# A change to a kernel

A Trainium2 kernel in Tile. Each change is traced through the code before it is run; then its result is given, and at the end why.

## The inputs

From the reference program:

~~~python
D_MODEL = 1024
BATCH = 1
SEQ = 512
DEPTH = 2
DEC_BATCH = 1
DEC_SEQ = 32
PAST_LEN = 1024
CHUNK = 64
N_A_LAYERS = DEPTH // 2
N_B_LAYERS = DEPTH - N_A_LAYERS
PLE_DIM = 256
D_FF = 2816
NORM_EPS = 1e-6
SSM_EXPAND = 2
D_INNER = SSM_EXPAND * D_MODEL
SSM_HEAD_DIM = 64
SSM_HEADS = D_INNER // SSM_HEAD_DIM
SSM_GROUPS = 4
SSM_HEADS_PER_GROUP = SSM_HEADS // SSM_GROUPS
D_STATE = 128
CONV_W = 4
CONV_DIM = D_INNER + 2 * SSM_GROUPS * D_STATE
IN_DIM = D_INNER + CONV_DIM + SSM_HEADS
SSD_CHUNK = CHUNK
SB_HEAD_DIM = 64
SB_HEADS = D_MODEL // SB_HEAD_DIM
SB_KV_HEADS = 4
SB_Q_PER_KV = SB_HEADS // SB_KV_HEADS
Q_BLOCK = 128
kernel_name = "yoco_mamba2_stickbreak_stream_step"
~~~

The reference program's inputs, by name, type and shape:

~~~text
x_prompt: float32 [1, 512, 1024]
x_sample: float32 [1, 32, 1024]
p_prompt: float32 [2, 1, 512, 256]
p_sample: float32 [2, 1, 32, 256]
state_ssm: float32 [1, 1, 32, 64, 128]
state_conv: float32 [1, 1, 3, 3072]
cache_k: float32 [1, 1024, 4, 64]
cache_v: float32 [1, 1024, 4, 64]
ffn_norm: float32 [2, 2, 1024]
ffn_w_gate: float32 [2, 2, 1024, 2816]
ffn_w_up: float32 [2, 2, 1024, 2816]
ffn_w_down: float32 [2, 2, 2816, 1024]
mix_norm: float32 [2, 1024]
ssm_w_in: float32 [1, 1024, 5152]
ssm_conv_w: float32 [1, 4, 3072]
ssm_conv_b: float32 [1, 3072]
ssm_dt_bias: float32 [1, 32]
ssm_a_log: float32 [1, 32]
ssm_d: float32 [1, 32]
ssm_norm: float32 [1, 2048]
ssm_w_out: float32 [1, 2048, 1024]
kv_norm: float32 [1024]
w_k: float32 [1024, 256]
w_v: float32 [1024, 256]
sb_w_q: float32 [1, 1024, 1024]
sb_w_o: float32 [1, 1024, 1024]
ple_norm: float32 [2, 1024]
ple_w_gate: float32 [2, 1024, 1024]
ple_w_proj: float32 [2, 256, 1024]
final_norm: float32 [1024]
~~~

## The kernel

This version passes the check below. Parts that the changes do not touch are left out, as marked.

~~~python
import concourse.bass as bass
import concourse.tile as tile
from concourse import mybir
F32 = mybir.dt.float32
F32R = mybir.dt.float32r
BF16 = mybir.dt.bfloat16
AF = mybir.ActivationFunctionType
ALU = mybir.AluOpType
P = 128
D = 1024
KC = D // P
TP = 512
TS = 32
T = TP + TS
H = T // 2
FF = 2816
NF = FF // P
GROUPS = ((0, 8), (8, 16), (16, 22))
NG = 4
NCH = 4
W = 547
SOFF = 515
# ... lines 23 to 33 stand in the diff
        pool = ctx.enter_context(tc.tile_pool(name="pool", bufs=1))
        def halves(ap):
            return ap.rearrange("p (a b) -> p a b", a=2)
        xg = {}
        def open_xg():
            xg["st"] = ExitStack()
            xg["pool"] = xg["st"].enter_context(tc.tile_pool(name="xg", bufs=1, side="right", reuse_waits="tile"))
        open_xg()
        ctx.callback(lambda: xg["st"].close())
        gains = const.tile([P, 10, KC], F32, name="gains")
        nc.sync.dma_start(gains, io["gains"])
        x = [pool.tile([P, T], F32, tag=f"x{c}", name=f"x{c}") for c in range(KC)]
        vecs = const.tile([P, 24 * 4 + 24 + 16 + 16 + 2], F32, name="vecs")
        nc.scalar.dma_start(vecs, io["vecs"])
# ... lines 48 to 54 left out
        nc.scalar.dma_start(hist, io["hist"])
        ones = const.tile([P, P], F32, name="ones")
        V.memset(ones, 1.0)
        epsb = const.tile([P, 1], F32, name="epsb")
        V.memset(epsb, EPS)
        ident = const.tile([P, P], F32, name="ident")
        G.affine_select(out=ident, in_=ones, compare_op=ALU.is_equal, fill=0.0, base=0, pattern=[[-1, P]], channel_multiplier=1)
        upper = const.tile([P, P], F32, name="upper")
        G.affine_select(out=upper, in_=ones, compare_op=ALU.is_ge, fill=0.0, base=0, pattern=[[1, P]], channel_multiplier=-1)
        identb = const.tile([P, P], BF16, name="identb")
        V.tensor_copy(identb, ident)
        def fetch_w(ap, n):
            raw = pool.tile([P, 1024], F32, tag="wraw", name="wraw", bufs=2)
            nc.sync.dma_start(raw[:, :n], ap)
            return raw
        def load_w(ap, n, eng=None, raw=None):
            if raw is None:
                raw = fetch_w(ap, n)
            hi = pool.tile([P, 1024], F32R, tag="whi", name="whi", bufs=2)
            S.activation(hi[:, :n], raw[:, :n], AF.Copy)
# ... lines 75 to 80 stand in the diff
            for k, (xh, xl) in enumerate(xs):
                wh = hi[:, off + k * P:off + (k + 1) * P]
                wl = lo[:, off + k * P:off + (k + 1) * P]
# ... lines 84 to 90 stand in the diff
            V.tensor_tensor(out=dst_lo, in0=src, in1=dst_hi.bitcast(F32), op=ALU.subtract)
        early = []
        for c in range(KC):
            if c in (0, 2):
                early.append(fetch_w(io["wgu"][0, 0, c // 2], 1024))
            nc.sync.dma_start(x[c], io["x"][:, c, :])
        class Norm:
            def __init__(self, name, ring=None, share=None):
                self.g = NORMS[name]
                self.name = name
                self.ring = ring
                self.share = share
                self.parts = [None] * KC
                self.acc = None
            def chunk(self, c):
                if self.ring is None:
                    h = xg["pool"].tile([P, T], F32R, tag=f"xh{c}", name=f"xh{c}")
                    l = xg["pool"].tile([P, T], F32R, tag=f"xl{c}", name=f"xl{c}")
                else:
                    h, l = self.ring()
                if self.share is None:
                    tag = "sq" if self.acc is not None else "acc"
                    sq = pool.tile([P, T], F32, tag=tag, name=tag, bufs=2 if tag == "sq" else 1)
                    S.activation(sq, x[c], AF.Square)
                    if self.acc is None:
                        self.acc = sq
                    else:
                        G.tensor_tensor(out=self.acc, in0=self.acc, in1=sq, op=ALU.add)
                gp = gains[:, self.g, c:c + 1]
                S.activation(h, x[c], AF.Identity, scale=gp)
                V.scalar_tensor_tensor(out=l, in0=x[c], scalar=gp, in1=h.bitcast(F32), op0=ALU.mult, op1=ALU.subtract)
                self.parts[c] = (h, l)
            def scale(self, psum):
                if self.share is not None:
                    self.r = self.share.r
                else:
                    self.r = rsqrt_of(psum, [self.acc], D)
                return self.r
        def rsqrt_of(psum, accs, n, tag="r"):
# ... lines 130 to 140 stand in the diff
            V.scalar_tensor_tensor(out=r, in0=m, scalar=1.5, in1=y, op0=ALU.add, op1=ALU.mult)
            return r
        def ffn(i, norm, after, psum, tmp, ring):
            r = None
            for lo_f, hi_f in GROUPS:
                hs = []
                for f in range(lo_f, hi_f):
                    wg = load_w(io["wgu"][i, f, 0], 1024, raw=early.pop(0) if early else None)
                    wu = load_w(io["wgu"][i, f, 1], 1024, raw=early.pop(0) if early else None)
                    pg = psum()
                    product(pg, wg, norm.parts)
                    if r is None:
                        r = norm.scale(psum)
                    pu = psum()
                    product(pu, wu, norm.parts)
                    rv = halves(r[:, :])
                    t = tmp.tile([P, T], F32, tag="ft", name="ft", bufs=2)
                    V.tensor_tensor(out=halves(t[:, :]), in0=pg[:, :, :H], in1=rv, op=ALU.mult)
                    S.activation(t, t, AF.Silu)
                    u = tmp.tile([P, T], F32, tag="fu", name="fu", bufs=2)
                    V.tensor_tensor(out=halves(u[:, :]), in0=pu[:, :, :H], in1=rv, op=ALU.mult)
                    G.tensor_tensor(out=u, in0=u, in1=t, op=ALU.mult)
                    h, l = ring()
                    split(h, l, u)
                    hs.append((h, l))
# ... lines 166 to 181 left out
        def ple(i, norm, after, psum, tmp):
            ps_in = ple_inputs(i, tmp)
            prj = tmp.tile([P, KC, T], F32, tag="plp", name="plp")
            for m in range(KC):
                if m % 4 == 0:
                    wp = load_w(io["wple"][i, m // 4], 1024)
                pp = psum()
# ... lines 189 to 203 left out
        def mamba(norm, after):
            with tc.tile_pool(name="mt", bufs=1, reuse_waits="tile") as tmp, \
                    tc.tile_pool(name="mp", bufs=2, space=bass.MemoryType.PSUM, reuse_waits="tile") as pm, \
                    tc.tile_pool(name="ma", bufs=4, space=bass.MemoryType.PSUM, reuse_waits="tile") as pa, \
                    tc.tile_pool(name="md", bufs=1, space=bass.MemoryType.DRAM) as pd:
                def psum():
                    return pm.tile([P, 2, 512], F32, tag="mm", name="mm")
# ... lines 211 to 301 left out
                def ssd(g, o):
                    y = tmp.tile([P, 4, T], F32, tag="y", name="y", bufs=1)
                    state = None
                    for c, (off, n) in enumerate(chunks):
# ... lines 306 to 333 left out
                            state = tmp.tile([P, 8, 64], F32, tag="st", name="st", bufs=3)
# ... lines 335 to 356 left out
                        new = tmp.tile([P, 8, 64], F32, tag="st", name="st", bufs=3)
# ... lines 358 to 369 left out
                def gnorm(g, y, z):
                    accs = []
                    for t in range(4):
# ... lines 373 to 378 left out
                        else:
                            accs = [sq]
                    rg = rsqrt_of(psum, accs, 512, tag="rg")
                    parts = []
# ... lines 383 to 390 left out
                def out_proj(g, parts):
                    for m in range(KC):
                        if m % 2 == 0:
                            wgt = load_w(io["wout"][g, m // 2], 1024)
# ... lines 395 to 401 left out
                for g in range(NG):
# ... lines 403 to 405 left out
                    if waiting is not None:
# ... lines 407 to 410 left out
        def keys(norm, psum, tmp, kvp):
            kT, vT, vtok, kk, kl = [], [], [], [], []
            r = None
            for a in range(2):
                for which, lst in ((0, kT), (1, vT)):
                    wgt = load_w(io["wkv"][which, a], 1024)
# ... lines 417 to 421 left out
                    V.tensor_tensor(out=halves(t[:, :]), in0=ps[:, :, :H], in1=halves(r[:, :]), op=ALU.mult)
                    nc.scalar.dma_start(io["kv_out"][which, a], t)
                    lst.append(t)
            for a in range(2):
                both = []
                low = kvp.tile([P, TP], F32R, name=f"kl{a}")
                for b in range(2):
                    own, other = slice(64 * b, 64 * b + 64), slice(64 - 64 * b, 128 - 64 * b)
                    t = kvp.tile([P, TP], F32R, name=f"kk{a}{b}")
                    S.activation(t[own, :], kT[a][own, :TP], AF.Copy)
                    V.tensor_tensor(out=low[own, :], in0=kT[a][own, :TP], in1=t[own, :].bitcast(F32), op=ALU.subtract)
                    S.activation(t[other, :], kT[a][own, :TP], AF.Copy)
                    both.append(t)
                kk.append(both)
                kl.append(low)
            for blk in range(5):
                n = P if blk < 4 else TS
                ps = psum()
                for a in range(2):
                    TE.transpose(ps[:n, 0, a * P:(a + 1) * P], vT[a][:, blk * P:blk * P + n], ident)
                t = kvp.tile([P, 256], F32, name=f"vt{blk}")
                V.tensor_copy(t[:n, :], ps[:n, 0, :256])
                vtok.append(t)
            return kT, kk, kl, vtok
        def attention(norm, after, kT, kk, kl, vtok):
# ... lines 447 to 480 stand in the diff
                    tri = tmp.tile([P, P], F32, name="tri")
                    G.affine_select(out=tri, in_=ones, compare_op=ALU.is_ge, fill=0.0, base=0, pattern=[[-1, P]], channel_multiplier=1)
                    V.tensor_scalar(ntri, tri, -1.0, None, op0=ALU.mult)
                    V.tensor_scalar(nones, ones, -1.0, None, op0=ALU.mult)
# ... lines 485 to 621 stand in the diff
            pp = st.enter_context(tc.tile_pool(name="fp", bufs=4, space=bass.MemoryType.PSUM, reuse_waits="tile"))
            def psum():
                return pp.tile([P, 2, 512], F32, tag="mm", name="mm")
            def ring():
                return (tmp.tile([P, T], F32R, tag="hh", name="hh", bufs=12),
                        tmp.tile([P, T], F32R, tag="hl", name="hl", bufs=12))
            return st, psum, tmp, ring
        n00 = Norm("f00")
        for c in range(KC):
            n00.chunk(c)
        st, psum, tmp, ring = phase()
        nm0 = Norm("m0")
        ffn(0, n00, nm0.chunk, psum, tmp, ring)
        st.close()
        n01 = Norm("f01")
        mamba(nm0, n01.chunk)
        kvp = ctx.enter_context(tc.tile_pool(name="kvp", bufs=1, reuse_waits="tile"))
        st, psum, tmp, ring = phase()
        np0 = Norm("p0", ring=ring)
        ffn(1, n01, np0.chunk, psum, tmp, ring)
        nkv = Norm("kv")
        ple(0, np0, nkv.chunk, psum, tmp)
        kvs = keys(nkv, psum, tmp, kvp)
        n10 = Norm("f10", share=nkv)
        for c in range(KC):
# ... lines 647 to 652 left out
        st, psum, tmp, ring = phase()
# ... lines 654 to 656 left out
        def last(c):
# ... lines 658 to 663 left out
                V.tensor_tensor(out=fin["acc"], in0=fin["acc"], in1=sq, op=ALU.add)
# ... lines 665 to 671 left out
def kernel(**inputs):
# ... lines 673 to 679 left out
    def rows(v):
# ... lines 681 to 707 left out
    wq = g["sb_w_q"][0].reshape(D, 2, 2, 4, 64).transpose(0, 1, 3, 2, 4).reshape(D, D)
    a["wq"] = units(wq)
    wo = g["sb_w_o"][0].reshape(2, 2, 4, 64, D).transpose(0, 2, 1, 3, 4).reshape(D, D)
# ... lines 711 to 717 left out
    arrays, io = {}, {}
    for name, v in a.items():
        v = np.ascontiguousarray(v)
        arrays["in_" + name] = v
        io[name] = nc.dram_tensor("in_" + name, v.shape, mybir.dt.from_np(v.dtype), kind="ExternalInput").ap()
    for name, shape in outs.items():
        io[name] = nc.dram_tensor("out_" + name, shape, F32, kind="ExternalOutput").ap()
# ... lines 725 to 731 left out
    kv = r["out_kv_out"].transpose(0, 3, 1, 2).reshape(2, T, 4, 64)
# ... lines 733 to 735 left out
~~~

## The check

Each version is built for the chip and then run in the instruction-level simulator with its race detector on. The run must end, and the outputs must be finite and agree with the reference within bounds. A version can fail by a data race, a semaphore race, a deadlock, NaN or inf, wrong values, a read of memory that it has not written, or a refusal by the build. The simulator fills memory that was never written with NaN and refuses most reads of bytes that still belong to an earlier tile. Tile gives a tile its slot at its first write; tiles of one tag take their slots in the order in which the code first writes them, while other ready work may be reordered; a deadlock over slots is found when the kernel is built.

## Change 1, to the kernel above

~~~diff
--- before.py
+++ after.py
@@ -23,11 +23,90 @@
 PAST = 1024
 EPS = 1e-6
 BIG = -1.0e30
-SP = 5
+NZ, NF1, NSP, NZT, NAT, NRUN = 6, 1, 9, 4, 4, 4
+ORDERED = "TVSG"
 NORMS = {"f00": 0, "f01": 1, "f10": 2, "f11": 3, "m0": 4, "m1": 5, "kv": 6, "p0": 7, "p1": 8, "fin": 9}
+class Plan:
+    LAG = 0.2
+    def __init__(self, slots):
+        self.busy = dict.fromkeys("TVSG", 0.0)
+        self.slots = {k: [0.0] * n for k, n in slots.items()}
+        self.events, self.chains = {}, []
+    def add(self, rank, chain):
+        c = {"rank": rank, "gen": chain, "t": 0.0, "on": None, "at": 0.0}
+        self.step(c)
+    def step(self, c):
+        for req in c["gen"]:
+            kind = req[0]
+            if kind == "put":
+                self.slots[req[1]].append(c["t"])
+            elif kind == "set":
+                self.events[req[1]] = c["t"]
+            elif kind == "sleep":
+                c["t"] += req[1]
+            elif kind == "spawn":
+                n = {"rank": c["rank"], "gen": req[1], "t": c["t"], "on": c["on"]}
+                self.step(n)
+            else:
+                c["req"] = req
+                if c not in self.chains:
+                    self.chains.append(c)
+                    self.chains.sort(key=lambda v: v["rank"])
+                return
+        if c in self.chains:
+            self.chains.remove(c)
+    def start(self, c):
+        kind, t = c["req"][0], c["t"]
+        if kind == "get":
+            free = self.slots[c["req"][1]]
+            return max(t, min(free)) if free else None
+        if kind == "wait":
+            when = [self.events.get(e) for e in c["req"][1:]]
+            return None if None in when else max([t] + when)
+        return max(t + (self.LAG if kind != c["on"] else 0.0), self.busy[kind])
+    def run(self):
+        while self.chains:
+            best = None
+            for c in self.chains:
+                t = self.start(c)
+                if t is not None and (best is None or t < best[0] - 1e-9):
+                    best = t, c
+            assert best is not None, [(c["rank"], c["req"][:2]) for c in self.chains]
+            t, c = best
+            kind = c["req"][0]
+            if kind == "get":
+                free = self.slots[c["req"][1]]
+                free.remove(min(free))
+                c["t"] = t
+            elif kind == "wait":
+                if t > c["t"]:
+                    c["on"] = None
+                c["t"] = t
+            else:
+                c["req"][2]()
+                c["t"] = self.busy[kind] = t + c["req"][1]
+                c["on"] = kind
+            self.step(c)
+def t_ns(n):
+    return n / 2400.0
+def s_ns(n, psum=False):
+    return n / 1200.0 + (0.052 if psum else 0.094)
+def v_ns(n):
+    return n / 960.0 + 0.069
 def _body(tc, io):
     nc = tc.nc
-    V, S, G, TE = nc.vector, nc.scalar, nc.gpsimd, nc.tensor
+    ordered = set()
+    class Engine:
+        def __init__(self, name, engine):
+            self.name, self.engine = name, engine
+        def __getattr__(self, op):
+            def emit(*args, **kw):
+                ins = getattr(self.engine, op)(*args, **kw)
+                if self.name in ordered:
+                    tc.keep_in_program_order(ins)
+                return ins
+            return emit
+    V, S, G, TE = (Engine(n, e) for n, e in (("V", nc.vector), ("S", nc.scalar), ("G", nc.gpsimd), ("T", nc.tensor)))
     from contextlib import ExitStack
     with ExitStack() as ctx:
         const = ctx.enter_context(tc.tile_pool(name="const", bufs=1))
@@ -75,6 +154,8 @@
             lo = pool.tile([P, 1024], F32R, tag="wlo", name="wlo", bufs=2)
             (eng or V).tensor_tensor(out=lo[:, :n], in0=raw[:, :n], in1=hi[:, :n].bitcast(F32), op=ALU.subtract)
             return hi, lo
+        def sides(ps):
+            return [p[:, :H] for p in ps] if isinstance(ps, list) else [ps[:, 0, :H], ps[:, 1, :H]]
         def product(ps, wgt, xs, first=True, last=True, off=0):
             hi, lo = wgt
             n = len(xs)
@@ -84,7 +165,7 @@
                 steps = ((wh, xh), (wh, xl), (wl, xh))
                 for j, (w, v) in enumerate(steps):
                     for a in range(2):
-                        TE.matmul(ps[:, a, :H], w, v[:, a * H:(a + 1) * H],
+                        TE.matmul(sides(ps)[a], w, v[:, a * H:(a + 1) * H],
                                   start=first and k == 0 and j == 0, stop=last and k == n - 1 and j == 2)
         def split(dst_hi, dst_lo, src):
             S.activation(dst_hi, src, AF.Copy)
@@ -130,11 +211,14 @@
             ps = psum()
             for i, acc in enumerate(accs):
                 for a in range(2):
-                    TE.matmul(ps[:, a, :H], ones, acc[:, a * H:(a + 1) * H], start=i == 0, stop=i == len(accs) - 1)
+                    TE.matmul(sides(ps)[a], ones, acc[:, a * H:(a + 1) * H], start=i == 0, stop=i == len(accs) - 1)
             y = pool.tile([P, T], F32, tag="sq", name="ry", bufs=2)
-            S.activation(halves(y[:, :]), ps[:, :, :H], AF.Abs_reciprocal_sqrt, bias=epsb, scale=1.0 / n)
             m = pool.tile([P, T], F32, tag="sq", name="rm", bufs=2)
-            V.tensor_scalar(halves(m[:, :]), ps[:, :, :H], -0.5 / n, -0.5 * EPS, op0=ALU.mult, op1=ALU.add)
+            pairs = [(slice(i * H, (i + 1) * H), p) for i, p in enumerate(sides(ps))] if isinstance(ps, list) else [(slice(0, T), None)]
+            for cols, p in pairs:
+                src, dst = (ps[:, :, :H], halves) if p is None else (p, lambda v: v)
+                S.activation(dst(y[:, cols]), src, AF.Abs_reciprocal_sqrt, bias=epsb, scale=1.0 / n)
+                V.tensor_scalar(dst(m[:, cols]), src, -0.5 / n, -0.5 * EPS, op0=ALU.mult, op1=ALU.add)
             V.tensor_tensor(out=m, in0=m, in1=y, op=ALU.mult)
             V.tensor_tensor(out=m, in0=m, in1=y, op=ALU.mult)
             r = pool.tile([P, T], F32, tag=tag, name=tag)
@@ -447,34 +531,29 @@
             with ExitStack() as keep, \
                     tc.tile_pool(name="ap", bufs=1, space=bass.MemoryType.PSUM, reuse_waits="tile") as pp:
                 qp = keep.enter_context(tc.tile_pool(name="aq", bufs=1, reuse_waits="tile"))
-                def psum(tag="mm"):
-                    return pp.tile([P, 2, 512], F32, tag=tag, name=tag, bufs=2 if tag == "z" else 1)
                 qT = [qp.tile([P, 4, T], F32, name=f"qT{a}") for a in range(2)]
-                def queries(a):
-                    for c in range(4 * a, 4 * a + 4):
-                        wgt = load_w(io["wq"][c], 1024)
-                        ps = psum("z" if c in (1, 2) else "mm")
-                        product(ps, wgt, norm.parts)
-                        if c == 0:
-                            norm.scale(lambda: psum("z"))
-                        V.scalar_tensor_tensor(out=halves(qT[a][:, c % 4, :]), in0=ps[:, :, :H], scalar=0.125,
-                                               in1=halves(norm.r[:, :]), op0=ALU.mult, op1=ALU.mult)
-                def mix(a, tmp, tags):
-                    parts = []
-                    for e in range(4):
-                        h = tmp.tile([P, T], F32R, name=f"oh{a}{e}")
-                        l = tmp.tile([P, T], F32R, name=f"ol{a}{e}")
-                        for i in range(2):
-                            cols = slice(i * H, (i + 1) * H)
-                            split(h[:, cols], l[:, cols], qT[a][:, e, cols])
-                        parts.append((h, l))
-                    for m in range(KC):
-                        wgt = load_w(io["wo"][m, :, 512 * a:512 * a + 512], 512)
-                        ps = psum(tags[m % len(tags)])
-                        product(ps, wgt, parts)
-                        V.tensor_tensor(out=halves(x[m][:, :]), in0=ps[:, :, :H], in1=halves(x[m][:, :]), op=ALU.add)
-                        if a == 1:
-                            after(m)
+                def bank(tag, bufs=1):
+                    return pp.tile([P, 512], F32, tag=tag, name=tag, bufs=bufs)
+                def two():
+                    return [bank("z", NZ), bank("z", NZ)]
+                def half_product(ps, wgt, parts, i, k0, k1):
+                    hi, lo = wgt
+                    for k in range(k0, k1):
+                        xh, xl = parts[k]
+                        wh, wl = hi[:, k * P:(k + 1) * P], lo[:, k * P:(k + 1) * P]
+                        for j, (w, v) in enumerate(((wh, xh), (wh, xl), (wl, xh))):
+                            TE.matmul(ps[:, :H], w, v[:, i * H:(i + 1) * H], start=k == 0 and j == 0,
+                                      stop=k == len(parts) - 1 and j == 2)
+                def query(a, e, i, ps):
+                    cols = slice(i * H, (i + 1) * H)
+                    V.scalar_tensor_tensor(out=qT[a][:, e, cols], in0=ps[:, :H], scalar=0.125, in1=norm.r[:, cols],
+                                           op0=ALU.mult, op1=ALU.mult)
+                def mixed(m, i, ps):
+                    cols = slice(i * H, (i + 1) * H)
+                    V.tensor_tensor(out=x[m][:, cols], in0=ps[:, :H], in1=x[m][:, cols], op=ALU.add)
+                def outputs(tp, a, tags):
+                    hi, lo = (tp.tile([P, 4, T], F32R, tag=t, name=n + str(a)) for t, n in zip(tags, ("oh", "ol")))
+                    return [(hi[:, e, :], lo[:, e, :]) for e in range(4)]
                 with tc.tile_pool(name="at", bufs=1, reuse_waits="tile") as tmp:
                     ntri = tmp.tile([P, P], F32R, name="ntri")
                     nones = tmp.tile([P, P], F32R, name="nones")
@@ -485,137 +564,315 @@
                     mask = tmp.tile([P, 4, P], BF16, name="mask")
                     G.memset(mask, 0.0)
                     G.affine_select(out=mask, in_=mask, compare_op=ALU.is_gt, fill=BIG, base=0, pattern=[[0, 4], [1, P]], channel_multiplier=-1)
-                    masks = tmp.tile([TS, 8, TS], BF16, name="masks")
+                    masks = tmp.tile([TS, 16, TS], BF16, name="masks")
                     G.memset(masks, 0.0)
-                    G.affine_select(out=masks, in_=masks, compare_op=ALU.is_gt, fill=BIG, base=0, pattern=[[0, 8], [1, TS]], channel_multiplier=-1)
+                    G.affine_select(out=masks, in_=masks, compare_op=ALU.is_gt, fill=BIG, base=0, pattern=[[0, 16], [1, TS]], channel_multiplier=-1)
                     mask = mask[:, :, :].rearrange("p a b -> p (a b)")
                     masks = masks[:, :, :].rearrange("p a b -> p (a b)")
-                    def query_parts(a):
-                        qq = []
+                    ax = {}
+                    qq, qs = {}, {}
+                    def own(b):
+                        return slice(64 * b, 64 * b + 64), slice(64 - 64 * b, 128 - 64 * b)
+                    def query_tiles(a, tp):
                         for b in range(2):
-                            own, other = slice(64 * b, 64 * b + 64), slice(64 - 64 * b, 128 - 64 * b)
-                            t = tmp.tile([P, 4, TP], F32R, tag=f"qq{b}", name=f"qq{b}")
-                            for e in range(4):
-                                S.activation(t[own, e, :], qT[a][own, e, :TP], AF.Copy)
-                                V.tensor_tensor(out=t[other, e, :], in0=qT[a][own, e, :TP], in1=t[own, e, :].bitcast(F32), op=ALU.subtract)
-                            qq.append(t)
-                        return qq
+                            qq[a, b] = tp.tile([P, 4, TP], F32R, tag=f"qq{a}{b}", name=f"qq{a}{b}")
+                    def query_high(a, b, e):
+                        mine, _ = own(b)
+                        S.activation(qq[a, b][mine, e, :], qT[a][mine, e, :TP], AF.Copy)
+                    def query_low(a, b, e):
+                        mine, other = own(b)
+                        V.tensor_tensor(out=qq[a, b][other, e, :], in0=qT[a][mine, e, :TP], in1=qq[a, b][mine, e, :].bitcast(F32),
+                                        op=ALU.subtract)
+                    def add(out, lhsT, rhs, start=False, stop=False):
+                        TE.matmul(out, lhsT, rhs, start=start, stop=stop, skip_group_check=True)
                     turn = [0]
                     def softplus(t, z):
                         turn[0] += 1
                         if turn[0] % 2:
-                            S.activation(t, z, AF.Abs)
-                            S.activation(t, t, AF.Exp, scale=-1.0)
-                            S.activation(t, t, AF.Ln, bias=1.0)
-                            V.scalar_tensor_tensor(out=t, in0=z, scalar=0.0, in1=t, op0=ALU.max, op1=ALU.add)
+                            yield "S", s_ns(512, True), lambda: S.activation(t, z, AF.Abs)
+                            yield "S", s_ns(512), lambda: S.activation(t, t, AF.Exp, scale=-1.0)
+                            yield "S", s_ns(512), lambda: S.activation(t, t, AF.Ln, bias=1.0)
+                            yield "V", v_ns(512), lambda: V.scalar_tensor_tensor(out=t, in0=z, scalar=0.0, in1=t, op0=ALU.max, op1=ALU.add)
                         else:
-                            V.tensor_scalar(t, z, 40.0, None, op0=ALU.min)
-                            S.activation(t, t, AF.Exp)
-                            S.activation(t, t, AF.Ln, bias=1.0)
-                            V.tensor_tensor(out=t, in0=z, in1=t, op=ALU.max)
-                    def parts_tile(width):
-                        return (tmp.tile([P, 2, width], F32R, tag="sh", name="sh", bufs=SP),
-                                tmp.tile([P, 2, width], F32R, tag="sl", name="sl", bufs=SP))
-                    def halve(sh, sl, t):
-                        G.tensor_scalar(sh, t, 1.0, 0.0, op0=ALU.mult, op1=ALU.add)
-                        V.tensor_tensor(out=sl, in0=t, in1=sh.bitcast(F32), op=ALU.subtract)
-                    def add(out, lhsT, rhs, start=False, stop=False):
-                        TE.matmul(out, lhsT, rhs, start=start, stop=stop, skip_group_check=True)
-                    def cum(out, n, b, later, sh, sl):
-                        for n2, h2, l2 in later:
-                            add(out, nones[:n2, :n], h2[:n2, b, :])
-                            add(out, nones[:n2, :n], l2[:n2, b, :])
-                        add(out, ntri[:n, :n], sh[:n, b, :])
-                        add(out, ntri[:n, :n], sl[:n, b, :], stop=True)
-                    def prompt(a, qb, qq):
-                        later = []
-                        po = pp.tile([P, 512], F32, tag="o", name="o", bufs=2)
-                        cols = slice(qb * P, (qb + 1) * P)
-                        for kb in range(qb, -1, -1):
-                            keys = slice(kb * P, (kb + 1) * P)
-                            ps = psum("z")
-                            sh, sl = parts_tile(512)
-                            at = tmp.tile([P, 2, 512], F32, tag="at", name="at", bufs=2)
+                            yield "V", v_ns(512), lambda: V.tensor_scalar(t, z, 40.0, None, op0=ALU.min)
+                            yield "S", s_ns(512), lambda: S.activation(t, t, AF.Exp)
+                            yield "S", s_ns(512), lambda: S.activation(t, t, AF.Ln, bias=1.0)
+                            yield "V", v_ns(512), lambda: V.tensor_tensor(out=t, in0=z, in1=t, op=ALU.max)
+                    def halve(t, sh, sl):
+                        yield "G", 0.588, lambda: G.tensor_scalar(sh, t, 1.0, 0.0, op0=ALU.mult, op1=ALU.add)
+                        yield "V", v_ns(512), lambda: V.tensor_tensor(out=sl, in0=t, in1=sh.bitcast(F32), op=ALU.subtract)
+                    def parts_tile():
+                        return (tmp.tile([P, 512], F32R, tag="sh", name="sh", bufs=NSP),
+                                tmp.tile([P, 512], F32R, tag="sl", name="sl", bufs=NSP))
+                    class Stream:
+                        def __init__(self, name, last, halves):
+                            self.name, self.last, self.halves = name, last, halves
+                            self.run, self.sums, self.at, self.out = {}, {}, {}, None
+                        def block(self, kb, b):
+                            last = self.last
+                            yield "wait", *self.needs(kb)
+                            yield "get", "s"
+                            yield "get", "z"
+                            ps = bank("z", NZ)
+                            n, cost, logits = self.logits(kb, b, ps)
+                            yield "T", cost, logits
+                            keep_run = kb == last and last > 1
+                            if keep_run:
+                                yield "get", "run"
+                                t = self.run[b] = tmp.tile([P, 512], F32, tag="run", name="run", bufs=NRUN)
+                                if n < P:
+                                    yield "G", 0.5, lambda: G.memset(t, 0.0)
+                            else:
+                                yield "get", "zt"
+                                t = tmp.tile([P, 512], F32, tag="zt", name="zt", bufs=NZT)
+                            yield from softplus(t[:n], ps[:n])
+                            sh, sl = parts_tile()
+                            yield from halve(t, sh, sl)
+                            if kb == last:
+                                self.sums[kb, b] = sh, sl
+                                yield "set", (self.name, kb, b)
+                                if not keep_run:
+                                    yield "put", "zt"
+                            elif kb > 0:
+                                yield "spawn", self.passed(kb, b, t)
+                            else:
+                                yield "put", "zt"
+                            if kb < last:
+                                yield "wait", (self.name, kb + 1, b)
+                                later = self.sums[kb + 1, b]
+                                def ahead():
+                                    add(ps, nones, later[0])
+                                    add(ps, nones, later[1])
+                                yield "T", 2 * t_ns(512), ahead
+                            def within():
+                                add(ps[:n], ntri[:n, :n], sh[:n])
+                                add(ps[:n], ntri[:n, :n], sl[:n], stop=True)
+                            yield "T", 2 * t_ns(512), within
+                            if kb < last or last == 0:
+                                yield "put", "s"
+                            if kb < last:
+                                yield "put", "s"
+                            number = self.first + last - kb
+                            if number >= NAT // 2:
+                                yield "wait", ("mixed", number - NAT // 2)
+                            at = self.at[kb, b] = tmp.tile([P, 512], F32, tag="at", name="at", bufs=NAT)
+                            yield "S", s_ns(512, True), lambda: S.activation(at[:n], ps[:n], AF.Exp)
+                            yield "put", "z"
+                            yield "set", (self.name, "at", kb, b)
+                        def passed(self, kb, b, t):
+                            yield "wait", (self.name, kb + 1, b)
+                            run = self.run[b]
+                            yield "get", "s"
+                            yield "G", 1.225, lambda: G.tensor_tensor(out=run, in0=run, in1=t, op=ALU.add)
+                            yield "put", "zt"
+                            sh, sl = parts_tile()
+                            yield from halve(run, sh, sl)
+                            self.sums[kb, b] = sh, sl
+                            yield "set", (self.name, kb, b)
+                            if kb == 1:
+                                yield "put", "run"
+                        def mix(self, kb):
+                            yield "wait", *[(self.name, "at", kb, b) for b in range(self.halves)]
+                            number = self.first + self.last - kb
+                            if number:
+                                yield "wait", ("mixed", number - 1)
+                            if kb == self.last:
+                                yield "get", "o"
+                                self.out = bank("o")
+                            yield self.values(kb)
+                            yield "set", ("mixed", number)
+                            if kb == 0:
+                                yield self.result()
+                                yield "put", "o"
+                                yield "set", ("o", self.name)
+                    class Prompt(Stream):
+                        def __init__(self, a, qb):
+                            super().__init__((a, qb), qb, 2)
+                            self.a, self.cols = a, slice(qb * P, (qb + 1) * P)
+                        def needs(self, kb):
+                            return [("q", self.a)]
+                        def logits(self, kb, b, ps):
+                            a, keys, rows = self.a, slice(kb * P, (kb + 1) * P), slice(64 * b, 64 * b + 64)
+                            def emit():
+                                zq = ps.rearrange("p (e q) -> p e q", e=4)
+                                add(zq, kk[a][b][:, keys], qq[a, b][:, :, self.cols], start=True)
+                                add(zq, kl[a][rows, keys], qq[a, b][rows, :, self.cols])
+                                if kb == self.last:
+                                    add(ps, identb, mask)
+                            return P, (3 if kb == self.last else 2) * t_ns(512), emit
+                        def values(self, kb):
+                            def emit():
+                                for b in range(2):
+                                    kv = 2 * self.a + b
+                                    add(self.out[64 * b:64 * b + 64, :], vtok[kb][:, kv * 64:kv * 64 + 64], self.at[kb, b],
+                                        start=kb == self.last, stop=kb == 0)
+                            return "T", 4 * t_ns(512), emit
+                        def result(self):
+                            return "V", v_ns(512), lambda: V.tensor_copy(qT[self.a][:, :, self.cols],
+                                                                         self.out.rearrange("p (e q) -> p e q", e=4))
+                    class Sample(Stream):
+                        def __init__(self):
+                            super().__init__("s", PAST // P, 1)
+                            self.cache = {}
+                        def needs(self, kb):
+                            return ["qs"] + ([("cache", kb)] if kb < self.last else [])
+                        def load(self):
+                            yield "wait", "ax"
+                            for kb in range(self.last - 1, -1, -1):
+                                yield "get", "cache"
+                                kc = ax["pool"].tile([P, 2, P], F32, tag="kc", name="kc", bufs=3)
+                                nc.sync.dma_start(kc, io["kc"][:, :, kb * P:(kb + 1) * P])
+                                vc = ax["pool"].tile([P, 256], F32, tag="vc", name="vc", bufs=3)
+                                nc.sync.dma_start(vc, io["vc"][:, kb, :])
+                                self.cache[kb] = kc, vc
+                                yield "spawn", self.loaded(kb)
+                        def loaded(self, kb):
+                            yield "sleep", 4.0
+                            yield "set", ("cache", kb)
+                        def logits(self, kb, b, ps):
+                            new = kb == self.last
+                            n = TS if new else P
+                            def emit():
+                                for a in range(2):
+                                    key = kT[a][:, TP:T] if new else self.cache[kb][0][:, a, :]
+                                    add(ps[:n, 256 * a:256 * a + 256], key, qs["t"][:, a].rearrange("p b e q -> p (b e q)"), start=a == 0)
+                                if new:
+                                    add(ps[:n], identb[:n, :n], masks)
+                            return n, (5 if new else 4) * t_ns(512), emit
+                        def values(self, kb):
+                            new = kb == self.last
+                            n = TS if new else P
+                            def emit():
+                                for a in range(2):
+                                    for b in range(2):
+                                        kv, at = 2 * a + b, 256 * a + 128 * b
+                                        vv = vtok[4][:TS, kv * 64:kv * 64 + 64] if new else self.cache[kb][1][:, kv * 64:kv * 64 + 64]
+                                        add(self.out[64 * b:64 * b + 64, a * P:(a + 1) * P], vv, self.at[kb, 0][:n, at:at + P],
+                                            start=new and a == 0, stop=kb == 0)
+                            return "T", 2 * t_ns(512), emit
+                        def result(self):
+                            def emit():
+                                for a in range(2):
+                                    V.tensor_copy(qT[a][:, :, TP:T], self.out[:, a * P:(a + 1) * P].rearrange("p (e q) -> p e q", e=4))
+                            return "V", 2 * v_ns(128), emit
+                        def mix(self, kb):
+                            yield from super().mix(kb)
+                            if kb < self.last:
+                                yield "put", "cache"
+                    def weights(name, aps, n):
+                        for k, ap in enumerate(aps):
+                            yield "get", "w"
+                            hi = pool.tile([P, 1024], F32R, tag="whi", name="whi", bufs=2)
+                            lo = pool.tile([P, 1024], F32R, tag="wlo", name="wlo", bufs=2)
+                            raw = fetch_w(ap, n)
+                            yield "sleep", 4.0
+                            yield "S", s_ns(n), lambda: S.activation(hi[:, :n], raw[:, :n], AF.Copy)
+                            yield "V", v_ns(n), lambda: V.tensor_tensor(out=lo[:, :n], in0=raw[:, :n], in1=hi[:, :n].bitcast(F32), op=ALU.subtract)
+                            loaded[name, k] = hi, lo
+                            yield "set", (name, k)
+                    loaded = {}
+                    def dense(name, count, parts, done):
+                        for k in range(count):
+                            yield "wait", (name, k)
+                            for i in range(2):
+                                yield "get", "f"
+                                ps = bank("f", NF1)
+                                for c in range(len(parts)):
+                                    yield "T", 3 * t_ns(H) + 0.01, lambda: half_product(ps, loaded[name, k], parts, i, c, c + 1)
+                                yield "spawn", leave(done, k, i, ps)
+                            yield "put", "w"
+                    def leave(done, k, i, ps):
+                        yield "V", v_ns(H), lambda: done(k, i, ps)
+                        yield "put", "f"
+                        yield "set", (done.__name__, k, i)
+                    def later_queries():
+                        def q1(k, i, ps):
+                            query(1, k, i, ps)
+                        yield from dense("wq", 4, norm.parts, q1)
+                        xg["st"].close()
+                        ax["pool"] = keep2.enter_context(tc.tile_pool(name="ax", bufs=1, reuse_waits="tile"))
+                        query_tiles(1, ax["pool"])
+                        yield "set", "ax"
+                    def sample_queries():
+                        yield "wait", "ax", ("q1", 3, 0), ("q1", 3, 1)
+                        t = qs["t"] = ax["pool"].tile([P, 2, 2, 4, TS], F32, name="qs")
+                        yield "G", 0.5, lambda: G.memset(t, 0.0)
+                        for a in range(2):
                             for b in range(2):
-                                rows = slice(64 * b, 64 * b + 64)
-                                z = ps[:, b, :]
-                                zq = z.rearrange("p (e q) -> p e q", e=4)
-                                add(zq, kk[a][b][:, keys], qq[b][:, :, cols], start=True)
-                                add(zq, kl[a][rows, keys], qq[b][rows, :, cols])
-                                if kb == qb:
-                                    add(z, identb, mask)
-                                t = tmp.tile([P, 512], F32, tag="zt", name="zt", bufs=3)
-                                softplus(t, z)
-                                halve(sh[:, b, :], sl[:, b, :], t)
+                                mine, _ = own(b)
+                                yield "V", v_ns(P), lambda: V.tensor_copy(t[mine, a, b], qT[a][mine, :, TP:T])
+                        yield "set", "qs"
+                    def later_query_parts():
+                        for e in range(4):
+                            yield "wait", "ax", ("q1", e, 0), ("q1", e, 1)
                             for b in range(2):
-                                cum(ps[:, b, :], P, b, later, sh, sl)
-                                S.activation(at[:, b, :], ps[:, b, :], AF.Exp)
-                            later.append((P, sh, sl))
-                            for b in range(2):
-                                kv = 2 * a + b
-                                add(po[64 * b:64 * b + 64, :], vtok[kb][:, kv * 64:kv * 64 + 64], at[:, b, :],
-                                    start=kb == qb, stop=kb == 0)
-                        V.tensor_copy(qT[a][:, :, cols], po[:, :].rearrange("p (e q) -> p e q", e=4))
-                    def sample(ax):
-                        later = []
-                        po = pp.tile([P, 512], F32, tag="o", name="o", bufs=2)
-                        run = ax.tile([P, 2, 256], F32, name="run")
-                        G.memset(run, 0.0)
-                        for kb in range(PAST // P, -1, -1):
-                            new = kb == PAST // P
-                            n = TS if new else P
-                            if not new:
-                                kc = ax.tile([P, 2, P], F32, tag="kc", name="kc", bufs=3)
-                                nc.scalar.dma_start(kc, io["kc"][:, :, kb * P:(kb + 1) * P])
-                                vc = ax.tile([P, 256], F32, tag="vc", name="vc", bufs=3)
-                                nc.scalar.dma_start(vc, io["vc"][:, kb, :])
-                            ps = psum("z")
-                            for a in range(2):
-                                for b in range(2):
-                                    rows = slice(64 * b, 64 * b + 64)
-                                    key = kT[a][rows, TP:T] if new else kc[rows, a, :]
-                                    add(ps[:n, b, a * P:(a + 1) * P].rearrange("p (e q) -> p e q", e=4), key, qT[a][rows, :, TP:T], start=a == 0)
-                            if new:
-                                for b in range(2):
-                                    add(ps[:n, b, :256], identb[:n, :n], masks)
-                            z = ps[:n, :, :256]
-                            t = tmp.tile([P, 2, 256], F32, tag="zt", name="zt", bufs=3)
-                            softplus(t[:n], z)
-                            sh, sl = parts_tile(256)
-                            halve(sh[:n], sl[:n], t[:n])
-                            for b in range(2):
-                                cum(ps[:n, b, :256], n, b, later, sh, sl)
-                            at = tmp.tile([P, 2, 256], F32, tag="at", name="at", bufs=2)
-                            S.activation(at[:n], z, AF.Exp)
-                            if kb > 0:
-                                G.tensor_tensor(out=run[:n], in0=run[:n], in1=t[:n], op=ALU.add)
-                                rh, rl = parts_tile(256)
-                                halve(rh, rl, run)
-                                later = [(P, rh, rl)]
-                            for a in range(2):
-                                for b in range(2):
-                                    kv = 2 * a + b
-                                    vv = vtok[4][:TS, kv * 64:kv * 64 + 64] if new else vc[:, kv * 64:kv * 64 + 64]
-                                    add(po[64 * b:64 * b + 64, a * P:(a + 1) * P], vv, at[:n, b, a * P:(a + 1) * P],
-                                        start=new and a == 0, stop=kb == 0)
-                        for a in range(2):
-                            V.tensor_copy(qT[a][:, :, TP:T], po[:, a * P:(a + 1) * P].rearrange("p (e q) -> p e q", e=4))
-                    queries(0)
+                                yield "S", s_ns(512), lambda: query_high(1, b, e)
+                                yield "V", v_ns(512), lambda: query_low(1, b, e)
+                        yield "set", ("q", 1)
+                    def first_mix():
+                        yield "wait", ("o", "s"), *[("o", (0, qb)) for qb in range(4)]
+                        parts = outputs(tmp, 0, ("qq00", "qq01"))
+                        for e, (h, l) in enumerate(parts):
+                            for i in range(2):
+                                cols = slice(i * H, (i + 1) * H)
+                                src = qT[0][:, e, cols]
+                                yield "S", s_ns(H), lambda: S.activation(h[:, cols], src, AF.Copy)
+                                yield "V", v_ns(H), lambda: V.tensor_tensor(out=l[:, cols], in0=src, in1=h[:, cols].bitcast(F32), op=ALU.subtract)
+                        def m0(k, i, ps):
+                            mixed(k, i, ps)
+                        yield from dense("wo", KC, parts, m0)
+                    for e in range(4):
+                        wgt = load_w(io["wq"][e], 1024)
+                        ps = two()
+                        product(ps, wgt, norm.parts)
+                        if e == 0:
+                            norm.scale(two)
+                        for i in range(2):
+                            query(0, e, i, ps[i])
                     tc.keep_in_program_order(S.preload_act_table_set("natural_log_exp_and_others"))
-                    qq = query_parts(0)
-                    for qb in (3, 0, 2, 1):
-                        prompt(0, qb, qq)
-                    queries(1)
-                    xg["st"].close()
-                    with tc.tile_pool(name="ax", bufs=1, reuse_waits="tile") as ax:
-                        sample(ax)
-                        qq = query_parts(1)
-                        for qb in (3, 0, 2, 1):
-                            prompt(1, qb, qq)
-                        mix(0, ax, ("mm",))
+                    query_tiles(0, tmp)
+                    for e in range(4):
+                        for b in range(2):
+                            query_high(0, b, e)
+                            query_low(0, b, e)
+                    ordered.update(ORDERED)
+                    with ExitStack() as keep2:
+                        plan = Plan({"z": NZ, "f": NF1, "o": 1, "s": NSP, "zt": NZT, "run": NRUN, "cache": 3, "w": 2})
+                        plan.events["q", 0] = 0.0
+                        sample = Sample()
+                        streams = [Prompt(0, 3), Prompt(0, 0), Prompt(0, 2), Prompt(0, 1), sample,
+                                   Prompt(1, 3), Prompt(1, 0), Prompt(1, 2), Prompt(1, 1)]
+                        number = 0
+                        for st in streams:
+                            st.first = number
+                            for kb in range(st.last, -1, -1):
+                                plan.add(number + 0.5, st.mix(kb))
+                                for b in range(st.halves):
+                                    plan.add(number + 0.1 * b, st.block(kb, b))
+                                number += 1
+                        plan.add(40, sample.load())
+                        plan.add(50, weights("wq", [io["wq"][c] for c in range(4, KC)], 1024))
+                        plan.add(58, sample_queries())
+                        plan.add(60, later_query_parts())
+                        plan.add(70, later_queries())
+                        plan.add(80, weights("wo", [io["wo"][m, :, :512] for m in range(KC)], 512))
+                        plan.add(90, first_mix())
+                        plan.run()
+                    ordered.clear()
                 open_xg()
                 op = keep.enter_context(tc.tile_pool(name="ao", bufs=1, reuse_waits="tile"))
-                mix(1, op, ("mm", "z", "z"))
+                parts = outputs(op, 1, ("oh", "ol"))
+                for i in range(2):
+                    cols = slice(i * H, (i + 1) * H)
+                    for e, (h, l) in enumerate(parts):
+                        split(h[:, cols], l[:, cols], qT[1][:, e, cols])
+                for m in range(KC):
+                    wgt = load_w(io["wo"][m, :, 512:], 512)
+                    ps = two()
+                    product(ps, wgt, parts)
+                    for i in range(2):
+                        mixed(m, i, ps[i])
+                    after(m)
         def phase():
             st = ExitStack()
             tmp = st.enter_context(tc.tile_pool(name="ff", bufs=1, reuse_waits="tile"))
~~~

### Trace

1. Hunks in order.
- Header: `SP` goes; slot constants, a `Plan` simulator and cost functions arrive; engines are wrapped in `Engine`, which calls `tc.keep_in_program_order` for names in `ordered`.
- `product`, `rsqrt_of`: `sides(ps)` accepts one two-bank tile or a list of two one-bank tiles.
- `attention`: PSUM becomes one-bank tags z (6), f (1), o (1). `queries`/`mix` are replaced by `query`, `mixed`, `half_product`, `outputs`.
- `masks` grows to 16 groups; `qq` gets a pair per `a`; new `run` (4), `zt` 4, `at` 4, `sh`/`sl` 9, all [P,512].
- `Stream`, `Prompt`, `Sample` generators, weight and dense chains; pool `ax` opens inside a chain; the tail mix for a=1 is inline.

2. PSUM. `bank` is [P,512] F32, 2 KiB, one bank. 6+1+1 = 8 banks, the whole memory. The first query needs `two()` for the product and `two()` for `norm.scale`: 4 of 6 z slots. H = 272 columns fits a bank. It fits exactly.

3. Late binding: do lambdas built in loops see a later `e` or `c`? `run` executes `c["req"][2]()` while the generator is suspended at that yield, then calls `self.step(c)`. So `half_product(..., c, c + 1)` and `query_high(1, b, e)` see current values. `leave(done, k, i, ps)` takes its values as arguments. That closes it.

4. Prompt, qb=3, half 0. kb=3: `keep_run`, t is `run`; logits start the bank with `start=True`, add `kl` and the mask; softplus, halve, `sums[3]`, no `ahead`; `within`; exp to `at`. kb=2: t is `zt`; `passed(2)` waits for `("sums" of 3)`'s event, adds t to run, splits it into `sums[2]`. The block adds `nones` times `sums[3]`. kb=0: no `passed`, `zt` put after the halve. `passed(1)` puts run. The suffix sum at each kb is the sum of all later keys, as wanted. Is `run` altered before its first halve reads it? The event is set after the halve is emitted, and Tile tracks the write-after-read.

5. qb=1: `keep_run` is false since last=1; `sums[1]` comes from `zt`, and kb=0 spawns no `passed`. qb=0: one block, `last == 0` puts its s. Neither touches an absent `run` key.

6. Slot count of s. The last block gets one and keeps it; a block with 0<kb<last puts two, its own and the later one, and `passed` gets one; kb=0 puts two. qb=3: gets 4+2, puts 6. Balanced. `at`: number n waits for `mixed(n-2)`, so at most numbers n-1 and n are live, 2+2 = 4 tiles. It matches `NAT`.

7. Can the plan stall? At time 0 numbers 0 to 3 and one half of 4 take all nine s; z goes to numbers 0, 1, 2. Number 1 then puts two s per half; `passed(2)` inherits rank 1.x, is already waiting, and ties go to the lower rank. Number 2 repeats this. Number 0's exp frees z for number 3, and zt returns through `passed`. This opening moves. A full run by hand is not formed; an assert would stop the build.

8. Weights: both `weights` chains ask for w at 0. wq (rank 50) takes one, wo (80) the other. wq's next get ties with wo's and wins by rank, so queries proceed on one slot while wo[0] holds its slot until `first_mix`. wo then advances after the prompts and sample. Does wq[6] need wo[0]'s slot of `whi`? Slots come from a free pool, so the freed one serves. No cycle, because every emission follows its slot's last emitted reader.

9. Sample. Last kb=8, n=32: `G.memset(t, 0.0)` covers the whole run tile before `t[:32]` is written, so the full `halve(t, sh, sl)` reads written bytes and rows 32 to 127 are zero; kb=7's full `nones` product is therefore right. `qs` is zeroed, then the diagonal blocks are filled; K=128 with zeros in the other half gives each b its own logits, columns 256a+128b+32e+q. `start=a == 0` clears the bank's bits, and the a=1 matmul overwrites where bits are clear, as the Trainium skill's PSUM page states. `values` reads `at[:32]` at 256a+128b, the same order. `masks` is [32,512], matching.

10. Of the `q1` events, `sample_queries` waits only for `("q1", 3, ·)`. Are e=0..2 emitted? f has one slot, put after each `query`, so earlier ones were emitted first.

11. Reuse. `xg` closes after all wq products are emitted; `ax` tiles wait per tile. `outputs(tmp, 0, ("qq00","qq01"))` reuses the a=0 tags: `first_mix` waits for all four `("o", (0, qb))`, after the last `qq` read. The sample result overwrites `qT[1][:, :, TP:T]` after `qs` was copied, and `qT[1][:, :, cols]` is overwritten after `("q",1)`.

12. Operands. GpSimd sees only SBUF: `t`, `run`, `sh`. VectorE takes one PSUM input each time. New `ps.rearrange` is called on a tile; existing code calls `h.bitcast(F32)` on tiles, so AP methods exist there, though `rearrange` itself is not shown on one.

13. Space. `at` pool now: 1536 (tri, ntri, nones) + 1024 + 1024 + 36864 + 8192 + 8192 + 8192 + 17408 = 82432; formerly 74752; growth 7680. kvp is 21760 with `kT` alone, total about 212330 of about 212,800; if `vT` also sits there it is about 216680. The pool of `vT` stands in lines left out; `vT` is not returned from `keys`, so it is needed only there. The total cannot be decided from the print, and it is close.

14. Weighing. The riskiest new access is the full-height read of the sample's `run` tile, closed by `G.memset(t, 0.0)`. The opening of the plan moves, slots balance and the values agree. The remaining doubts are the SBUF total and the unrun part of the plan; neither shows a failure. The forecast is that it passes.

Verdict before the run: it passes the check (chance of passing: 66 in 100).

### Result

The version passed the check.

## Why change 1 passed

A near version failed with a data race:

~~~text
PsumBankConflict: PSUM bank conflict (core 0): PE WRITE(z_19099) and the earlier PE WRITE(z_19099) both use PSUM bank 4, partitions 0-31, and nothing orders them: the earlier instruction is PE instruction #13910 and engine PE is only synchronized with PE instructions through #13885. PSUM collision: two Tensor Engine matmuls from different row tiles (stationary operands at SBUF partitions 0 and 64, tiling mode 64x32) write the same PSUM bank quadrant (partitions 0-31 and 0-31) without ordering. The PE array runs different row tiles of one tiling mode concurrently; on trn2 this is NRT error 1004 (PSUM_COLLISION) at 4 or more fp32 columns per matmul and silently wrong sums at 1-2 columns.
[cut]
~~~

From that version to this one (the hunks that bear on the fault; 4 others are left out):

~~~diff
--- before.py
+++ after.py
@@ -570,10 +571,10 @@
                     masks = masks[:, :, :].rearrange("p a b -> p (a b)")
                     ax = {}
-                    qq = {}
+                    qq, qs = {}, {}
                     def own(b):
                         return slice(64 * b, 64 * b + 64), slice(64 - 64 * b, 128 - 64 * b)
                     def query_tiles(a, tp):
                         for b in range(2):
-                            qq[a, b] = tp.tile([P, 4, TP], F32R, name=f"qq{a}{b}")
+                            qq[a, b] = tp.tile([P, 4, TP], F32R, tag=f"qq{a}{b}", name=f"qq{a}{b}")
                     def query_high(a, b, e):
                         mine, _ = own(b)
@@ -715,5 +716,5 @@
                             self.cache = {}
                         def needs(self, kb):
-                            return [("q", 1)] + ([("cache", kb)] if kb < self.last else [])
+                            return ["qs"] + ([("cache", kb)] if kb < self.last else [])
                         def load(self):
                             yield "wait", "ax"
@@ -734,9 +735,6 @@
                             def emit():
                                 for a in range(2):
-                                    for b in range(2):
-                                        rows = slice(64 * b, 64 * b + 64)
-                                        key = kT[a][rows, TP:T] if new else self.cache[kb][0][rows, a, :]
-                                        at = 256 * b + 128 * a
-                                        add(ps[:n, at:at + P].rearrange("p (e q) -> p e q", e=4), key, qT[a][rows, :, TP:T], start=a + b == 0)
+                                    key = kT[a][:, TP:T] if new else self.cache[kb][0][:, a, :]
+                                    add(ps[:n, 256 * a:256 * a + 256], key, qs["t"][:, a].rearrange("p b e q -> p (b e q)"), start=a == 0)
                                 if new:
                                     add(ps[:n], identb[:n, :n], masks)
@@ -748,5 +746,5 @@
                                 for a in range(2):
                                     for b in range(2):
-                                        kv, at = 2 * a + b, 256 * b + 128 * a
+                                        kv, at = 2 * a + b, 256 * a + 128 * b
                                         vv = vtok[4][:TS, kv * 64:kv * 64 + 64] if new else self.cache[kb][1][:, kv * 64:kv * 64 + 64]
                                         add(self.out[64 * b:64 * b + 64, a * P:(a + 1) * P], vv, self.at[kb, 0][:n, at:at + P],
@@ -796,4 +794,13 @@
                         query_tiles(1, ax["pool"])
                         yield "set", "ax"
+                    def sample_queries():
+                        yield "wait", "ax", ("q1", 3, 0), ("q1", 3, 1)
+                        t = qs["t"] = ax["pool"].tile([P, 2, 2, 4, TS], F32, name="qs")
+                        yield "G", 0.5, lambda: G.memset(t, 0.0)
+                        for a in range(2):
+                            for b in range(2):
+                                mine, _ = own(b)
+                                yield "V", v_ns(P), lambda: V.tensor_copy(t[mine, a, b], qT[a][mine, :, TP:T])
+                        yield "set", "qs"
                     def later_query_parts():
                         for e in range(4):
@@ -846,4 +853,5 @@
                         plan.add(40, sample.load())
                         plan.add(50, weights("wq", [io["wq"][c] for c in range(4, KC)], 1024))
+                        plan.add(58, sample_queries())
                         plan.add(60, later_query_parts())
                         plan.add(70, later_queries())
~~~

The place where this could most easily have broken is the sample's logits. Each z tile is one 2 KiB bank and now holds both key halves. The passing line contracts over all 128 partitions: `key = kT[a][:, TP:T] if new else self.cache[kb][0][:, a, :]`. The moving side is `qs["t"]`, zeroed by `G.memset(t, 0.0)` and filled only in its diagonal halves by `V.tensor_copy(t[mine, a, b], ...)`, so each b gets only its own head's product and every key matmul uses all 128 rows of the array; the new block's mask matmul, `identb[:n, :n]`, starts at partition 0.

The near version looped over b with `rows = slice(64 * b, 64 * b + 64)` and wrote `ps[:n, at:at + P]`, all in one bank. Its message names that: stationary operands at partitions 0 and 64, mode 64x32, one z tile, partitions 0-31. The width of 32 points to the new block (`n = TS`); the exact pair is likely two successive b matmuls.

The rule is in the message and on the Trainium skill's PSUM page: different row tiles of one tiling mode may not write one bank and quadrant together; disjoint columns do not help. The kernel before the change wrote `ps[:n, b, ...]`, a bank per b. In `Prompt.logits`, `rows` is fixed per z tile.

On a chip. No chip run of this version is shown, and a pass in the simulator leaves that open.

The trace in hindsight. The forecast was right. One aside in step 8 is false: `wo`'s second weight does not wait for the prompts and sample to advance, since it takes the slot that the last `wq` weight puts, before the sample's first block can start; that no cycle arises still stands. Step 9 came nearest to deciding it: it noted K=128 with zeros in the other half, but took this only as giving the right values and did not ask which row tiles share the bank. Step 14 therefore named the `run` tile's full-height read as the riskiest access, while the near run shows the row tiles were a real one. The result settles the doors left open: the plan's unrun part in step 7, `rearrange` on a tile in step 12, and the SBUF total in step 13, which rested on left-out lines; its sum recounts to about 212330 against about 212,800, and the build accepted it.

To carry over. When PSUM tiles shrink to one bank, list the start partition of the stationary operand of every matmul that writes each bank. Half-height operands at partitions 0 and 64 that, in one tiling mode, write the same quadrants of one bank with nothing to order them conflict; separate banks or one full-height contraction with zeros can cure it.
